# A change to a kernel

A Trainium2 kernel in raw Bass. Each change is traced through the code before it is run; then its result is given, and at the end why.

## The inputs

From the reference program:

~~~python
D_MODEL = 1024
BATCH = 1
SEQ = 2048
DEPTH = 1
N_META = 16
D_SSM = D_MODEL // 2
D_POOL = D_MODEL - D_SSM
SSM_GROUP = 16
SSM_GROUPS = D_SSM // SSM_GROUP
SSM_STATE = 64
POOL_WINDOWS = (2, 4, 8, 16)
POOL_GROUPS = len(POOL_WINDOWS)
POOL_GROUP_DIM = D_POOL // POOL_GROUPS
D_FF = ((8 * D_MODEL // 3 + 255) // 256) * 256
STEP_MIN = 1e-3
STEP_MAX = 1e-1
EPS = 1e-6
_first_inputs = first_inputs
_narrow_inputs = first_inputs
CHUNK = 64
D_MIX = D_MODEL
D_ATT = D_MIX // 2
N_ATT_HEADS = 8
ATT_HEAD_DIM = D_ATT // N_ATT_HEADS
LEFT_CHUNKS = 8
BAND = (LEFT_CHUNKS + 1) * CHUNK
REL_CLIP = 128
D_GLA_V = D_MIX - D_ATT
N_GLA_HEADS = 4
D_GLA_K = D_GLA_V // 2
GLA_HEAD_K = D_GLA_K // N_GLA_HEADS
GLA_HEAD_V = D_GLA_V // N_GLA_HEADS
GLA_LOW_RANK = 16
GLA_TAU = 16.0
D_PLE = 256
LN_EPS = 1e-5
RMS_EPS = 1e-6
DEEPNORM_ALPHA = (2.0 * DEPTH) ** 0.25
DEEPNORM_BETA = (8.0 * DEPTH) ** -0.25
D_IN_PROJ = 4 * D_ATT + 2 * D_GLA_K + 2 * D_GLA_V + GLA_LOW_RANK
def setup_inputs(seed=0):
    out = dict(first_inputs(seed))
    for name, value in second_inputs(seed + 1).items():
        if name != "x":
            out[name + "_2"] = value
    return out
def setup_inputs(seed=0):
    import zlib
    import numpy as np
    out = dict(_drawn_inputs(seed))
    spreads = {}
    factors = {}
    for name, (base, spread) in spreads.items():
        noise = np.random.default_rng([zlib.crc32(name.encode()), seed]).standard_normal(out[name].shape)
        drawn = base * np.exp(spread * noise) if base else spread * noise
        out[name] = __import__('jax').numpy.asarray(drawn.astype(out[name].dtype))
    for name, factor in factors.items():
        out[name] = (out[name] * factor).astype(out[name].dtype)
    return out
~~~

## The kernel

This version passes the check below. Parts that the changes do not touch are left out, as marked.

~~~python
import math
from contextlib import ExitStack
import numpy as np
import concourse.bass as bass
from concourse import mybir
F32 = mybir.dt.float32
F32R = mybir.dt.float32r
U32 = mybir.dt.uint32
ALU = mybir.AluOpType
ACT = mybir.ActivationFunctionType
AX = mybir.AxisListType
P = 128
D = 1024
KT = D // P
TOK = 2048
META = 16
NT = TOK // P
CH = 8
NCH = (TOK + META) // CH
MCH = META // CH
G, H, PS = 32, 16, 64
NQ = G // 2
W5 = 512
DFF = 2816
NJ = DFF // P
HALF = TOK // 2
# ... lines 27 to 31 left out
BAND_W = BAND_T * P
NHEAD = 8
AD = 64
# ... lines 35 to 48 left out
class Program:
# ... lines 50 to 56 left out
        self.at = {}
    def _sem(self, engine, name, by):
# ... lines 59 to 64 left out
        else:
            n = len(self.sems)
            self.sems.append(self.ctx.enter_context(self.nc.semaphore(
                f"{engine}_{'dma' if by == 16 else 'step'}{n}")))
            self.count.append(0)
        self.at[name] = (n, kind)
        return n
    def step(self, engine, name, run, waits, by=1):
        n = self._sem(engine, name, by)
        self.queue[engine].append((self.needed(engine, waits), run, self.sems[n], by))
        self.count[n] += by
        return (n, self.count[n])
    def needed(self, engine, waits):
# ... lines 78 to 80 left out
        need = [(n, v) for n, v in top.items() if v > self.waited.get((engine, n), 0)]
# ... lines 82 to 84 left out
    def hold(self, engine, *waits):
        self.queue[engine].append((self.needed(engine, waits), None, None, 0))
    def pe(self, name, run, *waits):
        return self.step("pe", name, run, waits)
    def act(self, name, run, *waits):
        return self.step("act", name, run, waits)
    def dve(self, name, run, *waits):
        return self.step("dve", name, run, waits)
# ... lines 93 to 126 left out
def turns(out, tiles, ident):
    def run(e):
        for j, tile in enumerate(tiles):
            ins = e.transpose(out[:, j * P:(j + 1) * P], tile, ident[:, :])
        return ins
    return run
def split_pair(pr, tag, hi, lo, src, *waits):
    a = pr.act(f"{tag}_hi", lambda e: e.activation(hi, src, ACT.Copy), *waits)
# ... lines 135 to 138 left out
def last_of(fns):
    def run(e):
        for f in fns:
            ins = f(e)
        return ins
    return run
def mm(out, l, r, first=True, last=True):
    return lambda e: e.matmul(out, l, r, start=first, stop=last)
def over_partitions(ap, width):
    return bass.AP(tensor=ap.tensor, offset=ap.offset, ap=[[0, P], [1, width]])
def build(nc, t, upto=99):
    ctx = ExitStack()
    with ctx:
        pr = Program(nc, ctx)
# ... lines 153 to 157 left out
        def sb(stack, name, shape, dt=F32, side=None):
            uses[name] = uses.get(name, 0) + 1
            n = name if uses[name] == 1 else f"{name}_{uses[name]}"
            return stack.enter_context(nc.sbuf_tensor(n, shape, dt, side=side))
# ... lines 162 to 165 left out
        banks = [ctx.enter_context(nc.psum_tensor(f"bank{i}", [P, 2, W5], F32)) for i in range(4)]
        def bank(i):
            return banks[i // 2][:, i % 2, :]
        ident = sb(ctx, "ident", [P, P])
        cols = sb(ctx, "cols", [P, t["cols"].shape[1]])
        c_at = t["_cols"]
        def col(name, i=0, n=1):
            return cols[:, c_at[name] + i:c_at[name] + i + n]
# ... lines 174 to 178 left out
        env = dict(pr=pr, sb=sb, scratch=scratch, dram=dram, bank=bank, banks=banks, ident=ident,
                   col=col, t=t, ident_ok=ident_ok, cols_ok=cols_ok, h1=h1, h2=h2, u_meta=u_meta,
# ... lines 181 to 189 left out
def rstd_from_sums(pr, tag, out, tmp, scale, eps, *waits):
    a = pr.dve(f"{tag}_ms", lambda e: e.tensor_scalar(tmp, tmp, scale, eps, ALU.mult, ALU.add), *waits)
# ... lines 192 to 194 left out
    sb = env["sb"]
# ... lines 196 to 205 left out
def input_projection(env, u_grp, vT):
    pr, sb, t, bank, ident, col = (env[k] for k in ("pr", "sb", "t", "bank", "ident", "col"))
    ident_ok, cols_ok = env["ident_ok"], env["cols_ok"]
    NX = 3
    with ExitStack() as st:
# ... lines 211 to 233 left out
        tiles = [-1] + list(range(NT))
# ... lines 235 to 237 left out
        def fetch(n):
            i, r = n % NX, tiles[n]
            if r < 0:
                loaded[n] = pr.load(f"x_in{i}", xr[0:META, i, :], t["meta_tokens"], meta_zero)
            else:
                loaded[n] = pr.load(f"x_in{i}", xr[:, i, :], xv[r // CH, r % CH], slot_free.get(i))
        def turn(n):
            i, x2 = n % NX, n % 2
            ready = [loaded[n], meta_zero]
            sq = pr.act("x_sq", lambda e: e.activation(
                junk[:, :], xr[:, i, :], ACT.Square, accum_out=ss[:, n:n + 1]), ready)
            oks = []
            for g in range(2):
                tr = pr.pe("x_turn", turns(bank(g), [xr[:, i, k * P:(k + 1) * P]
# ... lines 252 to 265 left out
        def multiply(n):
            x2, r = n % 2, tiles[n]
            outs = [bank(2 + 2 * x2), bank(3 + 2 * x2)]
# ... lines 269 to 276 left out
            scale = rs[:, n:n + 1]
# ... lines 278 to 328 left out
        pr, sb = env["pr"], env["sb"]
# ... lines 330 to 339 left out
def ssm_tables(env, tab):
    pr, sb, t, bank, ident, col = (env[k] for k in ("pr", "sb", "t", "bank", "ident", "col"))
    with ExitStack() as st:
        W = [sb(st, f"W{c}", [P, NQ, CH, H]) for c in "ri"]
        tmp = sb(st, "tab_tmp", [P, 4, NQ * P])
# ... lines 345 to 432 left out
        for c, E in ((0, tab["Er"]), (1, tab["Ei"])):
            for q0 in range(0, NQ, 4):
                b = n % 4
                tr = pr.pe("E_turn", turns(bank(b), [W[c][:, q, :, :] for q in range(q0, q0 + 4)],
# ... lines 437 to 463 left out
        for g0 in range(0, G, 8):
            b = 4 + 2 * ((g0 // 8) % 2)
            for side in range(2):
                fns = []
# ... lines 468 to 488 left out
        tab.update(ok=chain[0], e_ok=e_ok)
        pr.hold("sp", tab["M_ok"])
        pr.emit()
def ssm_run(env, tab, u_grp, g_tok):
    pr, sb, t, bank, ident = (env[k] for k in ("pr", "sb", "t", "bank", "ident"))
    with ExitStack() as st:
# ... lines 495 to 498 left out
        S = sb(st, "S_ring", [P, 2, 2, NCH])
# ... lines 500 to 511 left out
        def enter(q):
# ... lines 513 to 515 left out
            tr = pr.pe("U_turn", turns(ub, tiles, ident), ut_free[0])
# ... lines 517 to 524 left out
            fns = []
# ... lines 526 to 560 left out
        def leave(q):
            i = q % 2
            n = NCH - MCH
            fns = []
# ... lines 565 to 574 left out
        def back(q):
            i = q % 2
            tb = bank(1)
            tr = pr.pe("y_turn", turns(tb, [y[:, i, g, b * P:(b + 1) * P] for g in range(2)
# ... lines 579 to 595 left out
def gate_and_pool(env, g_tok, vT, yT):
    pr, sb, t, bank, ident, col = (env[k] for k in ("pr", "sb", "t", "bank", "ident", "col"))
    L = META + TOK
    with ExitStack() as st:
        win = [sb(st, f"win_{c}", [P, L]) for c in "ab"]
# ... lines 601 to 604 left out
        gw = sb(st, "glu_w_sb", [P, 4, P])
# ... lines 606 to 632 left out
        def pool_product(k, n):
# ... lines 634 to 638 left out
            pool_free[n] = pr.act("yp_out", lambda e: e.activation(
                dst, bank(4 + n).rearrange("d (p s) -> d p s", s=CH), ACT.Copy,
                scale=col("pscale", k)), mmd)
        def turn_g(n):
            q, m = divmod(n, 4)
            i = n % 2
            tr = pr.pe("g_turn", turns(bank(i), [g_tok[:, r // CH, r % CH, q * P:(q + 1) * P]
# ... lines 646 to 676 left out
    pr, sb, t = env["pr"], env["sb"], env["t"]
# ... lines 678 to 694 left out
def w_out_stage(env, yT):
    pr, sb, t, bank, col = (env[k] for k in ("pr", "sb", "t", "bank", "col"))
    NX, NB = 3, 7
    with ExitStack() as st:
# ... lines 699 to 703 left out
        sq = sb(st, "y_sq", [P, KT, P])
# ... lines 705 to 717 left out
        def fetch(n):
            x_in[n] = pr.load(f"x_res_in{n % NX}", xr[:, n % NX, :], xv[n // CH, n % CH],
                              x_free[n % NX])
# ... lines 721 to 740 left out
        def root(n):
# ... lines 742 to 745 left out
            sum_free = pr.dve("y_ms", lambda e: e.tensor_scalar(
                out, bank(7)[:, 0:2], 1.0 / W5, EPS, ALU.mult, ALU.add), s2_free)
            b = pr.act("y_root", lambda e: e.activation(out, out, ACT.Sqrt), sum_free)
            rs_ok[n] = pr.dve("y_rstd", lambda e: e.reciprocal(out, out), b)
        def multiply(n, part):
            nonlocal cnt
            i, ks, outs = n % 2, slice(4 * part, 4 * part + 4), []
            for half in range(2):
                b = cnt % NB
                cnt += 1
                cs = slice(half * W5, (half + 1) * W5)
                outs.append((b, pr.pe("wout_mm", contraction(
# ... lines 758 to 760 left out
            return outs
        def add(n, part, outs, was):
            x, oks = n % NX, []
            for half, (b, done) in enumerate(outs):
                cs = slice(half * W5, (half + 1) * W5)
                free[b] = pr.dve("h1", lambda e, b=b, cs=cs: e.scalar_tensor_tensor(
                    xr[:, x, cs], bank(b), rs[:, n, part:part + 1], xr[:, x, cs], ALU.mult,
                    ALU.add), done, rs_ok[n], x_in[n], was)
                oks.append(free[b])
            return oks
        split_w(0)
        split_y(0)
        fetch(0)
        for k in range(1, KT):
# ... lines 775 to 777 left out
        fetch(1)
        last_sq = None
        for n in range(NT):
            x = n % NX
            outs = multiply(n, 0)
            if n + 1 < NT:
                split_y(n + 1)
            first = add(n, 0, outs, None)
            outs = multiply(n, 1)
            if n + 1 < NT:
                root(n + 1)
            y_used[n % 2] = outs[1][1]
            done = add(n, 1, outs, first)
# ... lines 791 to 795 left out
            if n + 2 < NT:
                fetch(n + 2)
# ... lines 798 to 807 left out
def transposed_halves(env, tag, i, z, hi, lo, turned, banks2, *waits):
    pr, bank, ident = env["pr"], env["bank"], env["ident"]
    oks = []
    for g in range(2):
        b = banks2[g]
        tr = pr.pe(f"{tag}_turn", turns(bank(b), [z[:, k * P:(k + 1) * P]
                                                  for k in range(4 * g, 4 * g + 4)], ident),
                   turned.get(b), *waits)
        turned[b] = split_pair(pr, tag, hi[:, 4 * g:4 * g + 4, i * P:(i + 1) * P],
                               lo[:, 4 * g:4 * g + 4, i * P:(i + 1) * P],
                               bank(b).rearrange("p (j c) -> p j c", j=4), tr)
        oks.append(turned[b])
    return oks, tr
# ... lines 821 to 825 left out
class Leaving:
    def __init__(self, env, stack, acc):
        sb = env["sb"]
# ... lines 829 to 842 left out
    def normalise(self, tiles, ready):
        pr, acc = self.env["pr"], self.acc
        ts_ = slice(tiles[0], tiles[-1] + 1)
        for i in tiles:
            sq = self.junk_free = pr.act("h_sq", lambda e, i=i: e.activation(
                self.junk[:, :], acc[:, i, :], ACT.Square, accum_out=self.ss[:, i:i + 1]),
                ready.get(i), self.junk_free)
            y = pr.dve("h_gf", lambda e, i=i: e.tensor_tensor(
                acc[:, i, :], acc[:, i, :], self.gf[:, :], ALU.mult), sq, self.gf_ok)
            mv_ok = layer_norm_stats(pr, "li", acc[:, i, :], self.st6[:, i, :], self.mv[:, i, :], y)
        ss, mean, var = self.ss[:, ts_], self.mv[:, ts_, 0], self.mv[:, ts_, 1]
        a = pr.dve("li_eps", lambda e: e.tensor_scalar(ss, ss, LN_EPS / D, LN_EPS * EPS, ALU.mult,
                                                      ALU.add), sq)
        a = pr.dve("li_var", lambda e: e.tensor_tensor(ss, ss, var, ALU.add), a, mv_ok)
        a = pr.act("li_root", lambda e: e.activation(ss, ss, ACT.Sqrt), a)
        a = pr.dve("li_rstd", lambda e: e.reciprocal(self.rl[:, ts_], ss), a)
        a = pr.dve("li_shift", lambda e: e.scalar_tensor_tensor(
            self.shift[:, ts_], mean, -1.0, self.rl[:, ts_], ALU.mult, ALU.mult), a)
        out, g = {}, None
        for i in tiles:
            n = pr.act("h2_n", lambda e, i=i: e.activation(
                acc[:, i, :], acc[:, i, :], ACT.Identity, scale=self.rl[:, i:i + 1],
                bias=self.shift[:, i:i + 1]), a)
# ... lines 866 to 868 left out
    def store(self, half, tiles, g):
        pr, acc, out = self.env["pr"], self.acc, {}
        for i in tiles:
            b = pr.dve("h2_b", lambda e, i=i: e.tensor_tensor(
                acc[:, i, :], acc[:, i, :], self.lb[:, :], ALU.add), g[i], self.lb_ok)
            out[i] = pr.load(f"h2_st{i}", self.h2v[half, i], acc[:, i, :], b)
        return out
def feed_forward(env):
    pr, sb, t, bank, banks = (env[k] for k in ("pr", "sb", "t", "bank", "banks"))
    with ExitStack() as keep:
        acc = sb(keep, "ff_acc", [P, HT, D])
        leave = Leaving(env, keep, acc)
        with ExitStack() as st:
            g2, g2_ok = row_in(env, st, "g2")
            n_hi = sb(st, "n2_hi", [P, KT, HALF], F32R)
            n_lo = sb(st, "n2_lo", [P, KT, HALF], F32R)
# ... lines 885 to 903 left out
            def js(J):
                return slice(J % NJ * P, (J % NJ + 1) * P)
# ... lines 906 to 908 left out
            def split_gate_up(J):
                nonlocal gu_st_free
# ... lines 911 to 915 left out
            def split_down(J):
                nonlocal d_st_free
# ... lines 918 to 927 left out
            def turn_tile(i):
                x = i % 3
                oks, z_free[x] = transposed_halves(env, "n2T", i, z[:, x, :], n_hi, n_lo, bank_free,
                                                   (2 * (i % 2), 2 * (i % 2) + 1), z_ok[i], n_free)
                n_ok[i // 4] = oks if i % 4 == 0 else n_ok[i // 4] + oks
            def load_acc(half, i):
                acc_ok[i] = pr.load(f"acc_in{i}", acc[:, i, :], h1v[half, i], acc_ok.get(i))
            def gate_up(J, nh):
                i, cs = J % 2, slice(nh * W5, (nh + 1) * W5)
                done = []
                for m in range(2):
                    done.append(pr.pe("gate_up_mm", contraction(
                        bank(2 * nh + m),
                        [(wg_hi[:, i, m, k * P:(k + 1) * P], wg_lo[:, i, m, k * P:(k + 1) * P])
                         for k in range(KT)],
                        [(n_hi[:, k, cs], n_lo[:, k, cs]) for k in range(KT)]),
# ... lines 944 to 956 left out
            def down(J, m, pairs=(2, 3, 0)):
                i, d = J % 2, pairs[m % len(pairs)]
                rows = slice(m * P, (m + 1) * P)
                done = pr.pe("down_mm", last_of([contraction(
# ... lines 961 to 964 left out
                bank_free[2 * d] = bank_free[2 * d + 1] = acc_done[m] = pr.dve(
                    "ff_acc", lambda e: e.tensor_tensor(
                        acc[:, m, :].rearrange("p (a b) -> p a b", a=2),
                        acc[:, m, :].rearrange("p (a b) -> p a b", a=2), banks[d][:, :, :],
                        ALU.add), done, acc_ok[m])
# ... lines 970 to 1035 left out
def project(env, leave):
    pr, sb, t, bank = (env[k] for k in ("pr", "sb", "t", "bank"))
    for name, _, w, kind in BLOCKS:
        env["p_" + name] = env["scratch"]("p_" + name, [w, TOK] if kind == "T" else [TOK, w])
    with ExitStack() as st:
        hT_hi = sb(st, "hT_hi", [P, KT, HALF], F32R)
        hT_lo = sb(st, "hT_lo", [P, KT, HALF], F32R)
        hr = sb(st, "h2_ring", [P, 2, D])
        wst = sb(st, "pw_stage", [P, 2, 2, W5])
        w_hi = sb(st, "pw_hi", [P, 2, KT, W5], F32R)
        w_lo = sb(st, "pw_lo", [P, 2, KT, W5], F32R)
# ... lines 1047 to 1050 left out
        bank_free, o_free, cnt = {b: None for b in range(8)}, [None] * 4, 0
        nb = len(BLOCKS)
        runs = [(half, b) for half in range(2) for b in range(nb)]
        def weights(n, pieces=range(4)):
            _, c0, w, _ = BLOCKS[runs[n][1]]
            i = n % 2
            for piece in pieces:
                x, ks = piece % 2, slice(2 * piece, 2 * piece + 2)
# ... lines 1059 to 1061 left out
                w_ok.setdefault(n, []).append(st_free[x])
        def tile_in(half, i, b2, used=None):
            x, r0 = i % 2, half * HALF + i * P
            ld = pr.load(f"h2_in{x}", hr[:, x, :], env["h2"][r0:r0 + P, :], h_free[x], h2_ok.get(half))
            h_ok[half, i], h_free[x] = transposed_halves(
                env, "hT", i, hr[:, x, :], hT_hi, hT_lo, bank_free, b2, ld, used)
        def product(n, tiles, lhs, rhs, scale, func, dst, rows=P):
            nonlocal cnt
# ... lines 1070 to 1073 left out
            ev = bank_free[bk] = pr.act("proj_out", lambda e: e.activation(
                o_sb[0:rows, o, :], bank(bk)[0:rows, :], func, scale=scale), done, o_free[o])
            o_free[o] = pr.load(f"proj_st{o}", dst, o_sb[0:rows, o, :], ev, q="pool")
            return done
        def across(n, m):
            half, b = runs[n]
            name, i = BLOCKS[b][0], n % 2
            ms = slice(m * P, (m + 1) * P)
            return product(
                n, [m], [(hT_hi[:, k, ms], hT_lo[:, k, ms]) for k in range(KT)],
                [(w_hi[:, i, k, :], w_lo[:, i, k, :]) for k in range(KT)], 1.0,
                ACT.Silu if name in ("ag", "gg") else ACT.Copy,
                env["p_" + name][half * HALF + m * P:half * HALF + (m + 1) * P, :])
        def along(n, c, nh):
            half, b = runs[n]
            name, _, w, _ = BLOCKS[b]
            i, rows, cs = n % 2, min(w, P), slice(c * P, (c + 1) * P)
            t0, ts_ = half * HALF + nh * W5, slice(nh * W5, (nh + 1) * W5)
            scale = -0.125 if name == "q" else 0.125 if name == "gqk" and c < 2 else 1.0
            return product(
                n, range(4 * nh, 4 * nh + 4),
                [(w_hi[:, i, k, cs], w_lo[:, i, k, cs]) for k in range(KT)],
                [(hT_hi[:, k, ts_], hT_lo[:, k, ts_]) for k in range(KT)], scale, ACT.Copy,
# ... lines 1097 to 1099 left out
        used = {}
# ... lines 1101 to 1129 left out
        pr.hold("sp", o_free)
        pr.emit()
def band_attention(env):
    pr, sb, t, bank, banks, ident = (env[k] for k in ("pr", "sb", "t", "bank", "banks", "ident"))
    env["mix"] = mix = env["scratch"]("mix", [TOK, D])
    skew = env["skew"]
    with ExitStack() as st:
        bias = sb(st, "bias", [P, NHEAD, BAND_W])
        q_src = sb(st, "q_src", [P, TOK])
        k_src = sb(st, "k_src", [P, TOK])
        q_st = sb(st, "q_stack", [P, 2, TOK], F32R)
        k_hi = sb(st, "k_hi", [P, 2, TOK], F32R)
        k_lo = sb(st, "k_lo", [P, 2, TOK], F32R)
# ... lines 1143 to 1145 left out
        S = sb(st, "S_sb", [P, 3, BAND_W])
# ... lines 1147 to 1152 left out
        b_in = pr.load("bias_in", bias[:, :, :], bass.AP(
            tensor=skew[:, :, :].tensor, offset=P - 1,
            ap=[[EXT - 1, P], [P * EXT, NHEAD], [1, BAND_W]]))
        b1 = pr.dve("bias_end", lambda e: e.memset(bias[0:64, :, BAND_W - 64:BAND_W], -NEG), b_in)
        bias_ok = pr.dve("bias_end", lambda e: e.memset(bias[64:P, :, 0:64], -NEG), b1)
        src_ok, src_free, head_ok, head_free = {}, None, {}, [None] * 2
        v_ok, v_free, v_src_ok, v_src_free = {}, [None] * 2, {}, None
        ag_ok, ag_free, o_free = {}, [None] * 2, [None] * 2
# ... lines 1161 to 1163 left out
        units = [(h, qt) for h in range(NHEAD) for qt in range(NT)]
        def load_head(h):
            rows = slice(h * AD, (h + 1) * AD)
# ... lines 1167 to 1170 left out
            if h % 2 == 0:
                hp, cs = h // 2, slice(h * AD, (h + 2) * AD)
                v_src_ok[hp] = pr.load("v_in", v_src[:, :, :, :].rearrange(
                    "p m h c -> p m (h c)"), env["p_v"][:, cs].rearrange(
                    "(m p) c -> p m c", p=P), v_src_free)
                v_ok[hp] = []
                ag_ok[hp] = pr.load(f"ag_in{hp % 2}", ag[:, hp % 2, :, :], env["p_ag"][
                    :, cs].rearrange("(m p) c -> p m c", p=P), ag_free[hp % 2])
        def split_head(h, piece):
            nonlocal src_free, v_src_free
            what, n = divmod(piece, 4)
            i, ns = h % 2, slice(n * W5, (n + 1) * W5)
            if what == 0:
                ok = split_pair(pr, "k_split", k_hi[:, i, ns], k_lo[:, i, ns], k_src[:, ns],
                                src_ok[h], head_free[i])
                head_ok[h].append(ok)
            elif what == 1:
                a1 = pr.act("q_hi", lambda e: e.activation(q_st[:, i, ns], q_src[:, ns], ACT.Copy),
                            src_ok[h], head_free[i])
                low = slice(AD, P)
                ok = pr.dve("q_lo", lambda e: e.tensor_tensor(
                    q_st[low, i, ns], q_src[low, ns], q_st[low, i, ns].bitcast(F32),
                    ALU.subtract), a1)
                head_ok[h].append(ok)
                src_free = ok
            elif h % 2 == 0:
                hp, ms = h // 2, slice(4 * n, 4 * n + 4)
                v_src_free = split_pair(pr, "v_split", v_hl[:, hp % 2, ms, :, 0, :],
                                        v_hl[:, hp % 2, ms, :, 1, :], v_src[:, ms, :, :],
                                        v_src_ok[hp], v_free[hp % 2])
                v_ok[hp].append(v_src_free)
        def geometry(u):
            h, qt = units[u]
# ... lines 1204 to 1207 left out
        def scores(u):
            h, qt, nk, k0, W = geometry(u)
            i, pb = h % 2, banks[0]
            fns = []
            for c in range(0, W, W5):
                w = min(c + W5, W) - c
                ks = slice(k0 * P + c, k0 * P + c + w)
                for part, kk in enumerate((k_lo, k_hi)):
                    fns.append(mm(pb[:, c // W5, 0:w], q_st[:, i, qt * P:(qt + 1) * P],
                                  kk[:, i, ks], part == 0, part == 1))
            s_done[u] = pr.pe("score_mm", last_of(fns), head_ok[h], s_free)
            if qt == NT - 1:
                head_free[i] = s_done[u]
        def maximum(u):
            nonlocal s_free
            h, qt, nk, k0, W = geometry(u)
            x = u % 3
            m_ok[u] = s_free = pr.dve("score_max", lambda e: e.tensor_tensor_reduce(
                S[:, x, 0:W], joined(banks[0], W), bias[:, h, BAND_W - W:BAND_W], 1.0, 3e38,
                ALU.add, ALU.min, mx[:, u % 8, 0:1]), s_done[u], bias_ok, S_free[x])
        def exponentials(u):
            h, qt, nk, k0, W = geometry(u)
            x = u % 3
            e_ok[u] = S_free[x] = pr.act("exp", lambda e: e.activation(
                E[:, x, 0:W], S[:, x, 0:W], ACT.Exp, scale=-1.0, bias=mx[:, u % 8, 0:1],
                accum_out=mx[:, u % 8, 1:2]), m_ok[u], E_free[x])
        def turn_e(u):
            h, qt, nk, k0, W = geometry(u)
            x, pb = u % 3, banks[1 + u % 2]
            t_done[u] = E_free[x] = pr.pe("E_turn2", last_of([
                (lambda e, j=j: e.transpose(pb[:, j // 4, (j % 4) * P:(j % 4 + 1) * P],
                                            E[:, x, j * P:(j + 1) * P], ident[:, :]))
                for j in range(nk)]), e_ok[u], t_free[u % 2])
            hi_ok[u] = pr.act("ET_hi", lambda e: e.activation(
                ET_hi[:, x, 0:W], joined(pb, W), ACT.Copy), t_done[u], ET_free[x])
            r_ok[u] = pr.dve("sum_recip", lambda e: e.reciprocal(
                mx[:, u % 8, 2:3], mx[:, u % 8, 1:2]), e_ok[u])
        def lower(u):
            h, qt, nk, k0, W = geometry(u)
            x = u % 3
            et_ok[u] = t_free[u % 2] = pr.dve("ET_lo", lambda e: e.tensor_tensor(
                ET_lo[:, x, 0:W], joined(banks[1 + u % 2], W), ET_hi[:, x, 0:W].bitcast(F32),
                ALU.subtract), hi_ok[u], ET_free[x])
        def values(u):
            h, qt, nk, k0, W = geometry(u)
            hp, x, y = h // 2, u % 3, u % 2
            i, rows = hp % 2, slice(AD * (h % 2), AD * (h % 2 + 1))
            pb = bank(6 + y)
            done = pr.pe("pv_mm", last_of([
                mm(pb[:, 0:P], half[:, x, j * P:(j + 1) * P],
                   v_hl[:, i, k0 + j, h % 2, :, :].rearrange("p a c -> p (a c)"),
                   j == 0 and half is ET_lo, j == nk - 1 and half is ET_hi)
                for j in range(nk) for half in (ET_lo, ET_hi)]), et_ok[u], v_ok[hp], pv_free[y])
            ET_free[x] = done
            b = pr.dve("att_halves", lambda e: e.tensor_copy(lo_half[:, y, :], pb[:, AD:P]), done)
            pv_free[y] = f = pr.dve("att_sum", lambda e: e.tensor_tensor(
                lo_half[:, y, :], lo_half[:, y, :], pb[:, 0:AD], ALU.add), b)
            f = pr.dve("att_out", lambda e: e.scalar_tensor_tensor(
                o[:, i, qt, rows], lo_half[:, y, :], mx[:, u % 8, 2:3], ag[:, i, qt, rows],
                ALU.mult, ALU.mult), f, r_ok[u], o_free[i], ag_ok[hp])
            if qt == NT - 1 and h % 2 == 1:
                v_free[i], ag_free[i] = done, f
                o_free[i] = pr.load(f"att_st{i}", mix[:, hp * P:(hp + 1) * P].rearrange(
                    "(m p) c -> p m c", p=P), o[:, i, :, :], f)
        load_head(0)
        for piece in range(12):
            split_head(0, piece)
        n = len(units)
        for u in range(n + 4):
            h, qt = units[u] if u < n else (NHEAD, 0)
            if h + 1 < NHEAD:
                if qt == 2:
                    load_head(h + 1)
                if 4 <= qt < 16:
                    split_head(h + 1, qt - 4)
            if 3 <= u < n + 3:
                lower(u - 3)
            if u < n:
                scores(u)
                maximum(u)
            if 1 <= u <= n:
                exponentials(u - 1)
            if 2 <= u < n + 2:
                turn_e(u - 2)
            if u >= 4:
                values(u - 4)
        pr.hold("sp", o_free)
        pr.emit()
def gated_linear_attention(env, out_w):
    pr, sb, t, bank, banks, ident, col = (env[k] for k in (
        "pr", "sb", "t", "bank", "banks", "ident", "col"))
    C = 64
    NC = TOK // C
# ... lines 1301 to 1306 stand in the diff
            "gq", "gk", "gL", "eL", "eN", "q_fwd", "g_tmp"))
        reset = sb(st, "reset", [P, W5])
        lend = sb(st, "lend", [P, 2, UC])
        dec = sb(st, "dec", [P, 2, UC])
        v = sb(st, "gv_sb", [P, 2, UT, 2 * P])
        gate = sb(st, "gg_sb", [P, 2, UT, 2 * P])
        raw = sb(st, "o_raw", [P, 2, UT, 2 * P])
# ... lines 1314 to 1322 stand in the diff
        w_st = sb(st, "ow_stage", [P, 2, D])
        l_in = [pr.load("glr_in", lr_[:, :], env["p_glr"][:, :]),
                pr.load("glr_in", gw[:, :], t["w_gla_gate_2"][0])]
        rows = t["rows"]
        n_in = pr.load("ggain_in", gn[:, :], bass.AP(
            tensor=rows.tensor, offset=rows.offset + ROWS["gla_g"], ap=[[0, P], [1, 4 * P]]))
        m1 = pr.pool("g_const", lambda e: e.memset(reset[:, :], 1.0))
        m2 = pr.pool("g_const", lambda e: e.memset(reset[:, 0:W5:C], 0.0), m1)
        m3 = pr.pool("g_const", lambda e: e.memset(mask[:, :], 1.0), m2)
        for c in range(2):
            m3 = pr.pool("g_const", lambda e, c=c: e.affine_select(
                out=mask[C * c:C * (c + 1), :], in_=mask[C * c:C * (c + 1), :],
                compare_op=ALU.is_ge, fill=0.0, base=0, pattern=[[1, C]],
                channel_multiplier=-1), m3)
        const_ok = gg_last = m3
        units = [(hp, n) for hp in range(2) for n in range(NU)]
        S, used = {}, [[], []]
        w_free = [None, None]
        def fetch(u):
            hp, n = units[u]
            i, ts_ = u % 2, slice(n * W5, (n + 1) * W5)
            vs = slice(hp * 2 * P, (hp + 1) * 2 * P)
            w = list(used[i])
            S[u] = dict(
                qk=[pr.load(f"gqk_in{i}", buf[:, i, :], env["p_gqk"][r0 + hp * P:r0 + (hp + 1) * P,
                                                                    ts_], w)
                    for r0, buf in ((0, q), (2 * P, k))],
                v=pr.load(f"gv_in{i}", v[:, i, :, :], env["p_gv"][ts_, vs].rearrange(
                    "(m p) c -> p m c", p=P), w),
# ... lines 1352 to 1370 stand in the diff
                    g_ = bass.AP(tensor=g_.tensor, offset=g_.offset,
                                 ap=[list(g_.ap[0]), [0, UT], [1, P]])
                    gg_last = s["gg"] = pr.pool("g_gate", lambda e, o_=o_, g_=g_: e.tensor_tensor(
# ... lines 1374 to 1383 stand in the diff
                s["dec"] = pr.act("g_dec", lambda e: e.activation(dec[:, i, :], lend[:, i, :],
                                                                  ACT.Exp, scale=sc), b)
                b = pr.dve("g_left", lambda e: e.tensor_tensor(
                    T_.rearrange("p (n c) -> p n c", c=C), spread(lend[:, i, :], C),
                    L_.rearrange("p (n c) -> p n c", c=C), ALU.subtract), b)
                s["left"] = pr.act("g_kdecay", lambda e: e.activation(T_, T_, ACT.Exp, scale=sc), b)
            else:
                def mul(o, x, y, *w):
                    return pr.dve("g_mul", lambda e: e.tensor_tensor(o, x, y, ALU.mult), *w)
                s["kd"] = mul(T_, T_, k_, s["left"], s["qk"])
                s["qf"] = mul(qf_, q_, eL_, s["eL"])
                mul(eL_, k_, eL_, s["qf"])
                qn = mul(q_, q_, eN_, s["eN"])
                s["kn"] = mul(eN_, k_, eN_, qn)
        w_ok = []
        def split_w(kt):
            x = kt % 2
            ld = pr.load(f"ow_in{x}", w_st[:, x, :], t["w_out_2"][0, kt * P:(kt + 1) * P, :],
                         w_free[x])
# ... lines 1403 to 1415 stand in the diff
                r = slice(C * hh, C * (hh + 1))
                fns = []
# ... lines 1418 to 1437 stand in the diff
            for c in range(2):
                n = 2 * m + c
# ... lines 1440 to 1447 stand in the diff
                    mm(kb[C * hh:C * (hh + 1), 0:P], kdT[r, y, C * hh:C * (hh + 1)],
                       v[r, i, m % UT, hh * P:(hh + 1) * P]) for hh in range(2)]),
# ... lines 1450 to 1484 stand in the diff
            r_ok = rstd_from_sums(pr, "g_n", ssq[:, i], ssq[:, i], 1.0 / P, EPS, S[u]["sq"])
            for m_ in range(UT):
                for hh in range(2):
                    s_ = slice(hh * P, (hh + 1) * P)
                    f = pr.dve("g_final", lambda e, m_=m_, hh=hh, s_=s_: e.scalar_tensor_tensor(
                        raw[:, i, m_, s_], raw[:, i, m_, s_], ssq[:, i, m_, hh:hh + 1],
                        gate[:, i, m_, s_], ALU.mult, ALU.mult), r_ok, S[u]["gg"])
            used[i].append(f)
            raw_st[i] = pr.load(f"gla_st{i}", mix[n * W5:(n + 1) * W5, W5 + hp * 2 * P:
                                                  W5 + (hp + 1) * 2 * P].rearrange(
# ... lines 1495 to 1517 stand in the diff
def output_block(env, out_w):
    pr, sb, t, bank, banks, ident = (env[k] for k in ("pr", "sb", "t", "bank", "banks", "ident"))
    KP = 2
    NR = 4
    with ExitStack() as st:
        g_hi = sb(st, "og_hi", [P, KT, D], F32R)
        g_lo = sb(st, "og_lo", [P, KT, D], F32R)
        q_hi = sb(st, "oq_hi", [P, KP, D], F32R)
        q_lo = sb(st, "oq_lo", [P, KP, D], F32R)
        mix = sb(st, "mix_ring", [P, 2, D])
        x_hi = sb(st, "mT_hi", [P, KT, P], F32R)
        x_lo = sb(st, "mT_lo", [P, KT, P], F32R)
        y_hi = sb(st, "rT_hi", [P, KT, P], F32R)
        y_lo = sb(st, "rT_lo", [P, KT, P], F32R)
        pin = sb(st, "p_ring", [P, 3, KP * P])
        p_hi = sb(st, "pT_hi", [P, KP, P], F32R)
        p_lo = sb(st, "pT_lo", [P, KP, P], F32R)
        r = sb(st, "r_ring", [P, NR, D])
        g = sb(st, "ple_g", [P, 2, W5])
        bp, bp_ok = row_in(env, st, "b_ple")
        lg, lg_ok = row_in(env, st, "ln_g")
        lb, lb_ok = row_in(env, st, "ln_b")
        st6 = sb(st, "st6o", [P, 2, 12])
        mv = sb(st, "mvo", [P, 2, 2])
        rl = sb(st, "rlo", [P, 2, 2])
        m_in, r_in, p_in = {}, {}, {}
        m_free, r_free, p_free = [None] * 2, [None] * NR, [None] * 3
        x_ok, y_ok, pt_ok, x_used, y_used, pt_used = {}, {}, {}, None, None, None
        free = {b: None for b in range(8)}
        r_ok, g_free, gw_ok, qw_ok, last_pool = {}, [None] * 2, [], [], None
        def fetch(n):
            rows = slice(n * P, (n + 1) * P)
            m_in[n] = pr.load(f"mix_in{n % 2}", mix[:, n % 2, :], env["mix"][rows, :], m_free[n % 2])
            r_in[n] = pr.load(f"r_in{n % NR}", r[:, n % NR, :], env["h2"][rows, :], r_free[n % NR])
            p_in[n] = pr.load(f"p_in{n % 3}", pin[:, n % 3, :], t["p_2"][0, 0, rows, :], p_free[n % 3])
        def weights():
            for k in range(KP + KT):
                x = 2 + k % 2
                w, kk, hi, lo, oks = ((t["w_ple_2"], k, q_hi, q_lo, qw_ok) if k < KP else
# ... lines 1557 to 1559 left out
                oks.append(r_free[x])
# ... lines 1561 to 1563 left out
        def residual(n):
            nonlocal x_used
            x = n % NR
            r_ok[n] = []
            for c in range(2):
                cs = slice(c * W5, (c + 1) * W5)
                x_used = pr.pe("wo2_mm", contraction(
                    bank(c), [(x_hi[:, k, :], x_lo[:, k, :]) for k in range(KT)],
                    [(out_w[0][:, k, cs], out_w[1][:, k, cs]) for k in range(KT)]), x_ok[n], free[c])
                free[c] = pr.dve("r_mix", lambda e, c=c, cs=cs: e.scalar_tensor_tensor(
                    r[:, x, cs], r[:, x, cs], ALPHA, bank(c), ALU.mult, ALU.add), x_used, r_in[n])
                r_ok[n].append(free[c])
        def turn_r_p(n):
            y_ok[n], _ = transposed_halves(env, "rT", 0, r[:, n % NR, :], y_hi, y_lo, free, (6, 7),
                                           r_ok[n], y_used)
            tr = p_free[n % 3] = pr.pe("pT_turn", turns(bank(4), [
                pin[:, n % 3, k * P:(k + 1) * P] for k in range(KP)], ident), p_in[n], free[4])
            pt_ok[n] = free[4] = split_pair(
                pr, "pT", p_hi[:, :, :], p_lo[:, :, :],
                bank(4)[:, 0:KP * P].rearrange("p (j c) -> p j c", j=KP), tr, pt_used)
        def gates(n):
            nonlocal y_used, pt_used
            x, fin = n % NR, []
            pd = []
            for c in range(2):
                cs = slice(c * W5, (c + 1) * W5)
                pd.append(pr.pe("ple_mm", contraction(
# ... lines 1591 to 1594 left out
            for c in range(2):
                cs, gb = slice(c * W5, (c + 1) * W5), 6 + c
                y_used = pr.pe("gate_mm", contraction(
                    bank(gb), [(y_hi[:, k, :], y_lo[:, k, :]) for k in range(KT)],
                    [(g_hi[:, k, cs], g_lo[:, k, cs]) for k in range(KT)]), gw_ok, y_ok[n],
                    free[gb])
                a = free[gb] = pr.dve("gate_b", lambda e, c=c, cs=cs, gb=gb: e.tensor_tensor(
                    g[:, c, :], bank(gb), bp[:, cs], ALU.add), y_used, bp_ok, g_free[c])
# ... lines 1603 to 1606 left out
                g_free[c] = pr.dve("r_gate", lambda e, c=c, cs=cs: e.tensor_tensor(
                    r[:, x, cs], r[:, x, cs], g[:, c, :], ALU.add), a, y_ok[n])
                fin.append(g_free[c])
            return fin
        def leave(n, fin):
            nonlocal last_pool
# ... lines 1613 to 1617 left out
            b = pr.act("o_n", lambda e: e.activation(
                r[:, x, :], r[:, x, :], ACT.Identity, scale=rl[:, i, 0:1], bias=rl[:, i, 1:2]), b)
            b = pr.pool("o_g", lambda e: e.tensor_tensor(r[:, x, :], r[:, x, :], lg[:, :], ALU.mult),
                        b, lg_ok, last_pool)
            b = last_pool = pr.pool("o_b", lambda e: e.tensor_tensor(
                r[:, x, :], r[:, x, :], lb[:, :], ALU.add), b, lb_ok)
            r_free[x] = pr.load(f"out_st{x}", t["out"][0, n * P:(n + 1) * P, :], r[:, x, :], b)
        fetch(0)
        fetch(1)
        turn_mix(0)
        weights()
        for n in range(NT + 1):
# ... lines 1630 to 1635 left out
            if n + 2 < NT:
                fetch(n + 2)
# ... lines 1638 to 1643 left out
def laid_out(inp):
    f = {k: np.asarray(v) for k, v in inp.items()}
    pairs = {"g1": f["norm1_g"], "mixg": np.concatenate([f["ssm_norm_g"], f["pool_norm_g"]], -1),
             "pscale": f["pool_scale"], "glub": f["ssm_glu_b"], "bgate": f["b_gla_gate_2"],
             "lr": f["ssm_lambda_re"], "li": f["ssm_lambda_im"],
             "log_step": np.repeat(f["ssm_log_step"], PS)}
    at, parts, n = {}, [], 0
    for name, a in pairs.items():
        c = columns(a)
        at[name] = n
        n += c.shape[1]
        parts.append(c)
    out = {"cols": np.concatenate(parts, 1)}
# ... lines 1657 to 1678 left out
def kernel(**inputs):
# ... lines 1680 to 1682 left out
    arrays, at = laid_out(inputs)
# ... lines 1684 to 1686 left out
    t["out"] = nc.dram_tensor("out", (1, TOK, D), F32, kind="ExternalOutput").ap()
# ... lines 1688 to 1690 left out
~~~

## The check

Each version is built for the chip and then run in the instruction-level simulator with its race detector on. The run must end, and the outputs must be finite and agree with the reference within bounds. A version can fail by a data race, a semaphore race, a deadlock, NaN or inf, wrong values, a read of memory that it has not written, or a refusal by the build. The simulator fills memory that was never written with NaN and refuses most reads of bytes that still belong to an earlier tile.

## Change 1, to the kernel above

~~~diff
--- before.py
+++ after.py
@@ -1301,6 +1301,7 @@
     UT = 4
     UC = UT * P // C
     NU = NT // UT
+    NA, NS = 3, 6
     mix = env["mix"]
     with ExitStack() as st:
         q, k, L, eL, eN, qf, tmp = (sb(st, n, [P, 2, W5]) for n in (
@@ -1314,9 +1315,11 @@
         lr_ = sb(st, "glr_sb", [16, TOK])
         gw = sb(st, "w_gg", [16, 2 * P])
         mask = sb(st, "tri", [P, C])
-        att = sb(st, "g_att", [P, 2, 2, C])
+        logs = sb(st, "log_sig", [P, 2, TOK])
+        lgt = sb(st, "g_logit", [P, 2, TOK])
+        att = sb(st, "g_att", [P, NA, 2, C])
         kdT = sb(st, "kdT", [P, 2, P])
-        state = sb(st, "g_state", [P, 4, P])
+        state = sb(st, "g_state", [P, NS, P])
         ssq = sb(st, "g_ss", [P, 2, UT, 2])
         junk = sb(st, "g_junk", [P, 2, P])
         gn = sb(st, "g_gain", [P, 4 * P])
@@ -1352,19 +1355,32 @@
                 gate=pr.load(f"gg_in{i}", gate[:, i, :, :], env["p_gg"][ts_, vs].rearrange(
                     "(m p) c -> p m c", p=P), w), w=w)
         sc = 1.0 / 16.0
+        log_ok, logit = {}, {}
+        for hp in range(2):
+            logit[hp] = []
+            for n in range(4):
+                b, ns = 4 * hp + n, slice(n * W5, (n + 1) * W5)
+                d = pr.pe("glogit_mm", mm(bank(b), gw[:, hp * P:(hp + 1) * P], lr_[:, ns]), l_in)
+                if hp == 0:
+                    ev = pr.act("glogit0", lambda e, b=b, ns=ns: e.activation(
+                        lgt[:, 0, ns], bank(b), ACT.Identity, bias=col("bgate", 0)), d)
+                else:
+                    ev = pr.dve("glogit1", lambda e, b=b, ns=ns: e.tensor_scalar(
+                        lgt[:, 1, ns], bank(b), col("bgate", 1), None, ALU.add, ALU.bypass), d)
+                logit[hp].append(ev)
+        def log_sigmoid(hp):
+            L_, T_ = lgt[:, hp, :], logs[:, hp, :]
+            a = pr.act("g_abs", lambda e: e.activation(T_, L_, ACT.Abs), logit[hp])
+            a = pr.act("g_exp", lambda e: e.activation(T_, T_, ACT.Exp, scale=-1.0), a)
+            a = pr.act("g_ln", lambda e: e.activation(T_, T_, ACT.Ln, bias=1.0), a)
+            log_ok[hp] = pr.dve("g_logsig", lambda e: e.scalar_tensor_tensor(
+                T_, L_, 0.0, T_, ALU.min, ALU.subtract), a)
         def prepare(u, part):
             nonlocal gg_last
             hp, n = units[u]
             i, s = u % 2, S[u]
             L_, T_, eL_, eN_, q_, k_, qf_ = (x[:, i, :] for x in (L, tmp, eL, eN, q, k, qf))
             if part == 0:
-                d = pr.pe("glogit_mm", mm(bank(5), gw[:, hp * P:(hp + 1) * P],
-                                          lr_[:, n * W5:(n + 1) * W5]), l_in, S.get("logit"))
-                a = S["logit"] = s["L"] = pr.act("glogit", lambda e: e.activation(
-                    L_, bank(5), ACT.Identity, bias=col("bgate", hp)), d, s["w"])
-                a = pr.act("g_abs", lambda e: e.activation(T_, L_, ACT.Abs), a)
-                a = pr.act("g_exp", lambda e: e.activation(T_, T_, ACT.Exp, scale=-1.0), a)
-                s["ln"] = pr.act("g_ln", lambda e: e.activation(T_, T_, ACT.Ln, bias=1.0), a)
                 for hh in range(2):
                     o_ = slice(hh * P, (hh + 1) * P)
                     g_ = gn[:, hp * 2 * P + hh * P:hp * 2 * P + (hh + 1) * P]
@@ -1374,10 +1390,9 @@
                         gate[:, i, :, o_], gate[:, i, :, o_], g_, ALU.mult), s["gate"], n_in,
                         gg_last)
             elif part == 1:
-                b = pr.dve("g_logsig", lambda e: e.scalar_tensor_tensor(
-                    T_, L_, 0.0, T_, ALU.min, ALU.subtract), s["ln"], s["L"])
-                b = s["L"] = pr.dve("g_cumsum", lambda e: e.tensor_tensor_scan(
-                    L_, reset[:, :], T_, 0.0, ALU.mult, ALU.add), b, const_ok)
+                b = pr.dve("g_cumsum", lambda e: e.tensor_tensor_scan(
+                    L_, reset[:, :], logs[:, hp, n * W5:(n + 1) * W5], 0.0, ALU.mult, ALU.add),
+                    log_ok[hp], const_ok, s["w"])
                 s["eL"] = pr.act("g_eL", lambda e: e.activation(eL_, L_, ACT.Exp, scale=sc), b)
                 s["eN"] = pr.act("g_eN", lambda e: e.activation(eN_, L_, ACT.Exp, scale=-sc), b)
                 b = pr.dve("g_lend", lambda e: e.tensor_copy(lend[:, i, :], L[:, i, C - 1:W5:C]), b)
@@ -1403,13 +1418,15 @@
             w_free[x] = split_pair(pr, "ow", out_w[0][:, kt, :], out_w[1][:, kt, :], w_st[:, x, :],
                                    ld)
             w_ok.append(w_free[x])
-        att_ok, att_free, kd_free, kdT_ok = {}, [None] * 2, [None] * 2, {}
-        a_free, kv_free, o_free, kt_free = None, [None] * 2, None, None
-        state_ok, state_free, sq_last = {}, [None] * 4, [None, None]
+        att_ok, att_free, kd_free, kdT_ok = {}, [None] * NA, [None] * 2, {}
+        kt_free = o_free = logit[1]
+        a_free, kv_free = [logit[0], logit[1] + logit[0]], [logit[0], logit[1]]
+        state_ok, state_free, sq_last = {}, [None] * NS, [None, None]
         raw_st = [None] * 2
         def inner(m):
-            nonlocal a_free, kt_free
+            nonlocal kt_free
             y, u, i, m0 = m % 2, m // UT, m // UT % 2, m % UT * P
+            ab, ay = ((0, 1), (2, 5))[y], m % NA
             s = S[u]
             done = []
             for hh in range(2):
@@ -1418,20 +1435,21 @@
                 for c in range(2):
                     ts_ = slice(m0 + C * c, m0 + C * (c + 1))
                     for w, (l_, r_) in enumerate(((eN, qf), (eL, q))):
-                        fns.append(mm(bank(hh)[C * c:C * (c + 1), w * C:(w + 1) * C],
+                        fns.append(mm(bank(ab[hh])[C * c:C * (c + 1), w * C:(w + 1) * C],
                                       l_[r, i, ts_], r_[r, i, ts_]))
-                done.append(pr.pe("g_att_mm", last_of(fns), s["kn"], a_free))
+                done.append(pr.pe("g_att_mm", last_of(fns), s["kn"], a_free[y]))
             oks = []
             for hh in range(2):
                 a1 = pr.act("g_anti", lambda e, hh=hh: e.activation(
-                    att[:, y, hh, :], bank(hh)[:, C:2 * C], ACT.Copy), done[hh], att_free[y])
+                    att[:, ay, hh, :], bank(ab[hh])[:, C:2 * C], ACT.Copy), done[hh],
+                    att_free[ay])
                 oks.append(pr.dve("g_causal", lambda e, hh=hh: e.copy_predicated(
-                    att[:, y, hh, :], mask[:, :].bitcast(U32), bank(hh)[:, 0:C]),
+                    att[:, ay, hh, :], mask[:, :].bitcast(U32), bank(ab[hh])[:, 0:C]),
                     a1, done[hh], const_ok))
-            a_free = att_ok[m] = oks
-            tr = pr.pe("kd_turn", turns(bank(2), [tmp[:, i, m0:m0 + P]], ident), s["kd"], kt_free)
+            a_free[y] = att_ok[m] = oks
+            tr = pr.pe("kd_turn", turns(bank(7), [tmp[:, i, m0:m0 + P]], ident), s["kd"], kt_free)
             kdT_ok[m] = kt_free = pr.act("kdT_out", lambda e: e.activation(
-                kdT[:, y, :], bank(2)[:, 0:P], ACT.Copy), tr, kd_free[y])
+                kdT[:, y, :], bank(7)[:, 0:P], ACT.Copy), tr, kd_free[y])
         def carry(m):
             y, u = m % 2, m // UT
             i, s = u % 2, S[u]
@@ -1440,8 +1458,8 @@
                 if n % NC == NC - 1:
                     continue
                 if n % NC == 0:
-                    state_ok[n] = pr.dve("g_state", lambda e, n=n: e.memset(state[:, n % 4, :], 0.0),
-                                         state_free[n % 4])
+                    state_ok[n] = pr.dve("g_state", lambda e, n=n: e.memset(state[:, n % NS, :], 0.0),
+                                         state_free[n % NS])
                 r = slice(C * c, C * (c + 1))
                 kb = bank(3 + c)
                 kd_free[y] = done = pr.pe("kv_mm", last_of([
@@ -1450,35 +1468,33 @@
                     kdT_ok[m], s["v"], kv_free[c])
                 state_ok[n + 1] = kv_free[c] = pr.dve("g_state", lambda e, n=n, kb=kb:
                     e.scalar_tensor_tensor(
-                        state[:, (n + 1) % 4, :], state[:, n % 4, :], dec[:, i, n % UC:n % UC + 1],
+                        state[:, (n + 1) % NS, :], state[:, n % NS, :], dec[:, i, n % UC:n % UC + 1],
                         kb[:, 0:P], ALU.mult, ALU.add),
-                    done, s["dec"], state_ok[n], state_free[(n + 1) % 4])
+                    done, s["dec"], state_ok[n], state_free[(n + 1) % NS])
         def outer(m):
             nonlocal o_free
-            y, u = m % 2, m // UT
+            ay, u = m % NA, m // UT
             i, s, m_ = u % 2, S[u], m % UT
-            for hh in range(2):
-                r = slice(C * hh, C * (hh + 1))
-                for c in range(2):
-                    n = 2 * m + c
-                    rc = slice(C * c, C * (c + 1))
-                    ts_ = slice(m_ * P + C * c, m_ * P + C * (c + 1))
-                    ob = bank(6 + c)[rc, hh * P:(hh + 1) * P]
-                    a1 = pr.pe("g_o_mm", mm(ob, att[rc, y, hh, :], v[rc, i, m_, hh * P:(hh + 1) * P],
-                                            True, False), att_ok[m], s["v"], o_free)
-                    o_done = state_free[n % 4] = pr.pe(
-                        "g_o_mm", mm(ob, qf[r, i, ts_], state[r, n % 4, :], False, True),
-                        a1, state_ok[n], s["qf"])
-            att_free[y] = o_done
-            o_free = [pr.dve("g_raw", lambda e, c=c: e.tensor_copy(
-                raw[C * c:C * (c + 1), i, m_, :], bank(6 + c)[C * c:C * (c + 1), 0:2 * P]), o_done,
-                raw_st[i]) for c in range(2)]
+            parts = [(hh, c, bank(6)[C * c:C * (c + 1), hh * P:(hh + 1) * P])
+                     for c in range(2) for hh in range(2)]
+            for hh, c, ob in parts:
+                rc = slice(C * c, C * (c + 1))
+                r, n = slice(C * hh, C * (hh + 1)), 2 * m + c
+                ts_ = slice(m_ * P + C * c, m_ * P + C * (c + 1))
+                a1 = pr.pe("g_o_mm", mm(ob, att[rc, ay, hh, :], v[rc, i, m_, hh * P:(hh + 1) * P],
+                                        True, False), att_ok[m], s["v"], o_free)
+                o_done = state_free[n % NS] = pr.pe(
+                    "g_o_mm", mm(ob, qf[r, i, ts_], state[r, n % NS, :], False, True),
+                    a1, state_ok[n], s["qf"])
+            att_free[ay] = o_done
+            o_free = pr.dve("g_raw", lambda e: e.tensor_copy(
+                raw[:, i, m_, :], bank(6)[:, 0:2 * P]), o_done, raw_st[i])
             for hh in range(2):
                 sq_last[hh] = s["sq"] = pr.act("g_sq", lambda e, hh=hh: e.activation(
                     junk[:, hh, :], raw[:, i, m_, hh * P:(hh + 1) * P], ACT.Square,
                     accum_out=ssq[:, i, m_, hh:hh + 1]), o_free, sq_last[hh])
             if m_ == UT - 1:
-                used[i] = [o_done, s["sq"]] + o_free
+                used[i] = [o_done, s["sq"], o_free]
         def finish(u):
             hp, n = units[u]
             i = u % 2
@@ -1495,23 +1511,30 @@
                 "(m p) c -> p m c", p=P), raw[:, i, :, :], f)
         nt = len(units) * UT
         fetch(0)
+        log_sigmoid(0)
         for part in range(3):
             prepare(0, part)
-        fetch(1)
-        for m in range(nt + 1):
+        for m in range(nt + 2):
             u, m_ = divmod(m, UT)
             if m < nt:
                 inner(m)
-            if m >= 1:
+            if 1 <= m <= nt:
                 carry(m - 1)
-                outer(m - 1)
-            if m_ == 0 and u >= 1:
+            if m >= 2:
+                outer(m - 2)
+            if m_ == 1 and u >= 1:
                 finish(u - 1)
-                if u + 1 < len(units):
+            if u + 1 < len(units):
+                if m_ == 1:
                     fetch(u + 1)
-            if m < nt and m_ >= 1 and u + 1 < len(units):
-                prepare(u + 1, m_ - 1)
-            if m % 4 == 2 and m // 4 < KT:
+                if m_ == 2:
+                    prepare(u + 1, 0)
+                    prepare(u + 1, 1)
+                if m_ == 3:
+                    prepare(u + 1, 2)
+            if m == 1:
+                log_sigmoid(1)
+            if m % 4 == 0 and m // 4 < KT:
                 split_w(m // 4)
         pr.hold("sp", raw_st)
         pr.emit()
~~~

### Trace

**Step 1. Hunks in order.**
- `NA, NS = 3, 6`: ring sizes.
- New SBUF `logs` and `lgt`, `[P, 2, TOK]`; `att` goes from 2 to 3 slots, `state` from 4 to 6.
- Logits for both `hp` are computed up front into banks 0 to 7 and evacuated by ACT (`hp` 0) or DVE (`hp` 1); `log_sigmoid(hp)` fills `logs`.
- `prepare` part 0 keeps only the gate product; part 1 scans from `logs` into `L`.
- The free lists start from `logit`.
- `inner`: score banks (0,1) or (2,5) by parity; `kd_turn` moves to bank 7.
- `carry`: `state` index modulo 6.
- `outer`: `att` index modulo 3, all output in bank 6, loop order now `c` outside `hh`, one `g_raw`.
- Main loop: `outer` lags by two; `finish`, `fetch`, `prepare` and `split_w` move.

**Step 2. Space.** `logs` and `lgt` add 16 KiB each, the rings 1.5 KiB. The visible tiles are seven 4 KiB buffers, `v`/`gate`/`raw` at 24, `lr_` 8, `w_st` 8, the two new ones at 32, and small ones near 12. If `out_w` is a pair of `[P, KT, D]`, it takes 64. The sum is near 176 KiB, far from about 208.

**Step 3. Early logits.** `b = 4 * hp + n` gives banks 0 to 3 to `hp` 0 and 4 to 7 to `hp` 1, one writer each. Which later first use could overtake an evacuation? Banks 0, 1 wait on `logit[0]`; 2, 5 on `logit[1] + logit[0]`; 3 on `logit[0]`; 4 on `logit[1]`; 6 and 7 on `kt_free = o_free = logit[1]`. Every bank's evacuator is in its list.

The DVE evacuation reads PSUM with an SBUF pointer scalar, both starting at partition 0; output is fp32 SBUF. `None` with `ALU.bypass` is an ordinary single-operation form.

**Step 4. Log-sigmoid.** `g_abs` waits for `logit[hp]`; each later instruction waits for `a`. `log_ok[0]` exists before `prepare(0, 1)`. `log_ok[1]` is made at m=1 and first used by `prepare(4, 1)` at m=14. No read precedes its writer.

**Step 5. Buffers of a unit.** Fetches: `fetch(0)` before the loop, `fetch(1)` at m=1, `fetch(u+1)` at m=4u+1, last `fetch(7)` at m=25. At m=5, `outer(3)` sets `used[0] = [o_done, s["sq"], o_free]`, `finish(0)` appends `f`, then `fetch(2)` copies it. `o_free` is now a single event, matching the list.

`L` is written by `g_cumsum`, which waits on `s["w"]`. Does `tmp`, first written now by `g_left`, escape? It waits for `b`, descending from that scan, and the last `kd_turn` of unit u-2 precedes `o_done` on PE. Closed. `dec` is rewritten after `g_lend`, which depends on `f`, queued on DVE after the last `g_state` reading it.

**Step 6. Rings.** `inner(m)` waits on `att_free[m % 3]`, set by `outer(m-3)` in iteration m-1. For m=3 that is `outer(1)`'s neighbour `outer(0)`, run at m=2. `carry(m-1)` writes up to chunk 2m, slot 2m modulo 6, last read as chunk 2m-6 by `outer(m-3)`, already issued. At `hp` change, chunk 32 uses slot 2, freed by chunk 26. `kdT` has two slots; `inner(m)` waits for `carry(m-2)`.

End: m=32 runs `carry(31)` and `outer(30)`; m=33 runs `outer(31)` and `finish(7)`. `split_w` runs at m=0, 4, ..., 28, eight times. All waits name earlier-issued steps, so no cycle arises.

**Step 7. Row tiles in `inner` and `carry`.** The Trainium skill's PSUM page says that different row tiles must not write one PSUM bank at once, that software must order them, and that overlap in one bank × quadrant raises a collision. In `inner`, `hh` fixes the row half `r` and also the bank `ab[hh]`: one row tile per bank. In `carry`, `c` fixes both. These hold.

**Step 8. Row tiles in `outer`.** Row half of the first product is `rc`, from `c`; of the second it is `r`, from `hh`. Output partitions come from `c`. All go to bank 6. By hand:
- (c0,hh0): att rows 0-63, out 0-63; state rows 0-63, waits `a1`.
- (c0,hh1): att rows 0-63, following rows 0-63; state rows 64-127, waits `a1`.
- (c1,hh0): att rows 64-127, out 64-127, following rows 64-127; state rows 0-63, out 64-127, waits `a1`.
- (c1,hh1): att rows 64-127, out 64-127, following the state product on rows 0-63.

Does the last att product wait for that state product? Its waits are `att_ok[m], s["v"], o_free`. `o_free` is the previous tile's evacuation, or `logit[1]` in the first tile; `att_ok` is earlier. None includes the `o_done` just issued. So a matmul from row tile 64 follows one from row tile 0 into bank 6, partitions 64-127, columns 128-255 against 0-127, without a wait.

**Step 9. Does PE queue order save it?** The tensor page says that MATMULs start and complete in order, but also that those in distinct row groups run concurrently, starting about 4 ns apart. In-order completion does not prevent overlapping writes. The `att` product also has `start=True`, whose bit clearing covers bank 6 on the quadrants still being accumulated by the other.

How did the former order avoid this? It used `bank(6 + c)` with `hh` outside: state (hh0,c1), rows 0-63, bank 7, was followed by att (hh1,c0), rows 0-63, bank 6; the next visit to bank 7 came after an `a1` wait that completes later than the former product. Each pair mixing row halves in one bank had a wait between. The new order removes that for (c1,hh0) to (c1,hh1), in every tile from `outer(0)` on.

**Step 10. Remaining places.** Accumulation groups in bank 6 are sequential in program order, so apart from the overlap `start=True` clears only finished groups. `g_raw` waits for the last `o_done`, and PE completes in order, so all four groups are covered. `finish` reads `ssq` after `s["sq"]`.

**Step 11. Weighing.** Buffers, rings, fetch order and the free lists close. The one open place is bank 6 in `outer`: two TensorE writes from different row tiles into the same bank and quadrants with nothing ordering them, met in the first tile. The forecast is a data race in PSUM. The remaining doubt is whether the detector takes PE queue order as enough between row tiles; the explicit `a1` waits between PE products suggest that it does not.

Verdict before the run: it fails with a data race (chance of passing: 33 in 100).

### Result

The version failed with a data race.

~~~text
PsumBankConflict: PSUM bank conflict (core 0): PE WRITE(bank3) and the earlier PE WRITE(bank3) both use PSUM bank 6, partitions 64-95, and nothing orders them: the earlier instruction is PE instruction #13853 and engine PE is only synchronized with PE instructions through #13852. PSUM collision: two Tensor Engine matmuls from different row tiles (stationary operands at SBUF partitions 0 and 64, tiling mode 64x64) write the same PSUM bank quadrant (partitions 64-127 and 64-127) without ordering. The PE array runs different row tiles of one tiling mode concurrently; on trn2 this is NRT error 1004 (PSUM_COLLISION) at 4 or more fp32 columns per matmul and silently wrong sums at 1-2 columns.
Prior Instruction I-26750 :  PE Matmult wait:S[pe_step64]>=5 out=[dt.float32@bank3_set+65536:[[1024, 64], [1, 128]]] in=[dt.float32@g_state_set+128:[[768, 64], [1, 128]], dt.float32@q_fwd_set+64:[[1024, 64], [1, 64]]] start_tensor_calc=False stop_tensor_calc=True tile_size=(64, 64) tile_position=(0, 64)  update:S[pe_step64]++1
Current Instruction I-26751 :  PE Matmult out=[dt.float32@bank3_set+65664:[[1024, 64], [1, 128]]] in=[dt.float32@gv_sb_set+131200:[[2048, 64], [1, 128]], dt.float32@g_att_set+24640:[[384, 64], [1, 64]]] start_tensor_calc=True stop_tensor_calc=False tile_size=(64, 64) tile_position=(64, 64)  update:S[pe_step64]++1
~~~

## Trying a fix

Step 8 found this. I-26750 is the (c1,hh0) state product, row tile 0; I-26751 is the (c1,hh1) att product, row tile 64. Both write bank 6, and the latter has no wait. It must wait for the preceding `o_done`, which keeps one bank and `g_raw`.

~~~diff
--- before.py
+++ after.py
@@ -1484,5 +1484,5 @@
                 a1 = pr.pe("g_o_mm", mm(ob, att[rc, ay, hh, :], v[rc, i, m_, hh * P:(hh + 1) * P],
                                         True, False), att_ok[m], s["v"], o_free)
-                o_done = state_free[n % NS] = pr.pe(
+                o_done = o_free = state_free[n % NS] = pr.pe(
                     "g_o_mm", mm(ob, qf[r, i, ts_], state[r, n % NS, :], False, True),
                     a1, state_ok[n], s["qf"])
~~~

Each att product after the first in a tile now waits for the state product before it, and each state product already waits for `a1`, so every bank 6 write is ordered. The first still waits for the previous `g_raw`, because `o_free` is reassigned after the loop. All waits name earlier steps, and no space or count changes. The remaining risk is a later fault that the first-tile stop hid, in the moved `prepare` or the rings. Chance of passing: 82 in 100.

The patched version passed the check.

The run confirms the order in bank 6; the patched version was not run on a chip. The patch cures the fault and keeps the change, but adds more order than needed: of three new waits a tile, only the one before (c1,hh1) changes row tile within a quadrant. The other two stand between products of one row tile, which the rule does not ask to be ordered by a wait. "The first still waits for the previous `g_raw`" is false for tile 0, which waits on `logit[1]`. No other printed place needs mending.

## Why change 1 failed

The deciding rule is in both the message and the Trainium skill's PSUM page: TensorE writes from different row tiles of one tiling mode into one bank × quadrant need software ordering, which queue order does not give. The skill measured error 1004 or wrong sums, so a chip would be harmed too. Before the change, with `hh` outside, an `a1` wait between the visits to bank 7 protected these lines.

On a chip: not run.

The trace in hindsight. The forecast of the change was right. Step 8 decided it: it set row tile against output partitions for the four blocks and found the pair without a wait.

Step 9's account of the former order holds. The failing run settles step 11's doubt: PE queue order alone does not satisfy the detector between these two row tiles' writes to bank 6. The patched version's pass agrees with steps 3 to 7, which found the free lists, buffers, rings and other products closed, though no run tested those hunks alone.

Step 2's total used an assumed `out_w`, allocated in left-out lines, and step 3's reading of `ALU.bypass` cites no rule.

To carry over. When a change merges matmul outputs into one PSUM bank or reorders their loops, list each matmul's row tile, tiling mode, bank and output quadrants in issue order, and wherever the row tile changes within one tiling mode on the same bank and quadrant, require that the two writes are ordered by an explicit drain or by a semaphore wait that covers the earlier matmul: on that matmul itself, on one that completes after it, or on an instruction that has waited for either.
